# A change to a kernel

A Trainium2 kernel in raw Bass. Each change is traced through the code before it is run; then its result is given, and at the end why.

## The inputs

From the reference program:

~~~python
D_MODEL = 1024
BATCH = 1
SEQ = 512
DEPTH = 2
DEC_BATCH = 8
DEC_SEQ = 1
PAST_LEN = 4096
PAGE_SIZE = 128
D_MIX = D_MODEL
POOL_WIDTH = D_MIX // 4
POOL_WINDOWS = (2, 4, 8, 16)
POOL_GROUPS = len(POOL_WINDOWS)
POOL_GROUP_DIM = POOL_WIDTH // POOL_GROUPS
POOL_STATE = max(POOL_WINDOWS) - 1
MLSTM_WIDTH = D_MIX // 2
MLSTM_HEADS = 4
MLSTM_HEAD_DIM = MLSTM_WIDTH // MLSTM_HEADS
MLSTM_CHUNK = 128
GMLP_WIDTH = D_MIX // 4
GMLP_GROUPS = 4
GMLP_GROUP_DIM = GMLP_WIDTH // GMLP_GROUPS
GMLP_CHUNK = 128
D_IN = POOL_WIDTH + 4 * MLSTM_WIDTH + 2 * MLSTM_HEADS + 2 * GMLP_WIDTH
D_FF = 2816
N_EXPERTS = 8
TOP_K = 2
D_FF_EXPERT = 1408
PLE_DIM = 256
N_DENSE = (DEPTH + 1) // 2
N_MOE = DEPTH // 2
RMS_EPS = 1e-6
kernel_name = "hybrid_pool_mlstm_gmlp_decoder_step"
~~~

The reference program's inputs, by name, type and shape:

~~~text
x_prompt: float32 [1, 512, 1024]
x_sample: float32 [8, 1, 1024]
state_pool: float32 [2, 8, 15, 256]
state_mlstm_C: float32 [2, 8, 4, 128, 128]
state_mlstm_n: float32 [2, 8, 4, 128]
state_mlstm_m: float32 [2, 8, 4]
p_prompt: float32 [2, 1, 512, 256]
p_sample: float32 [2, 8, 1, 256]
norm_mix_pre: float32 [2, 1024]
norm_mix_post: float32 [2, 1024]
norm_ffn_pre: float32 [2, 1024]
norm_ffn_post: float32 [2, 1024]
norm_ple: float32 [2, 1024]
w_in: float32 [2, 1024, 2824]
pool_w: float32 [2, 4, 64, 64]
pool_scale: float32 [2, 256]
mlstm_b_i: float32 [2, 4]
mlstm_b_f: float32 [2, 4]
mlstm_norm_w: float32 [2, 512]
gmlp_norm_w: float32 [2, 256]
gmlp_ws: float32 [2, 4, 128, 128]
gmlp_bs: float32 [2, 4, 128]
w_out: float32 [2, 1024, 1024]
ffn_w_gate: float32 [1, 1024, 2816]
ffn_w_up: float32 [1, 1024, 2816]
ffn_w_down: float32 [1, 2816, 1024]
moe_router_w: float32 [1, 1024, 8]
moe_router_b: float32 [1, 8]
moe_w_gate: float32 [1, 8, 1024, 1408]
moe_w_up: float32 [1, 8, 1024, 1408]
moe_w_down: float32 [1, 8, 1408, 1024]
ple_w_gate: float32 [2, 1024, 1024]
ple_w_proj: float32 [2, 256, 1024]
~~~

## The kernel

This version passes the check below. Parts that the changes do not touch are left out, as marked.

~~~python
import concourse.bass as bass
from concourse import mybir
from contextlib import ExitStack
f32 = mybir.dt.float32
f32r = mybir.dt.float32r
u32 = mybir.dt.uint32
ACT = mybir.ActivationFunctionType
ALU = mybir.AluOpType
AXX = mybir.AxisListType.X
P = 128
DEPTH, DM, SEQ, NB = 2, 1024, 512, 8
TOK = SEQ + NB
HALF = TOK // 2
DC = DM // P
TT = SEQ // P
H, DH = 4, 128
NE, FS = 8, 1408
FCH = FS // P
KMAX = FCH
# ... lines 20 to 27 left out
Z_POOL, Z_Q, Z_K, Z_V, Z_O, Z_GU, Z_GV = 0, 2, 6, 10, 14, 18, 20
WIN_P, WOUT_P, GU_P, DOWN_P, PLE_P = 11, 4, 11, 4, 8
CAP = 160
CAP2 = CAP - P
# ... lines 32 to 34 left out
def win_base(L):
    return 0 if L == 0 else ple_base(0) + PLE_P
def wout_base(L):
    return win_base(L) + WIN_P
def ffn_base(L):
    return wout_base(L) + WOUT_P
def ple_base(L):
    return ffn_base(L) + SLICES[L] * (GU_P + DOWN_P)
# ... lines 43 to 47 left out
def build(nc, A, O):
    ctx = ExitStack()
    with ctx:
        def sb(name, shape, dt=f32):
            return ctx.enter_context(nc.sbuf_tensor(name, shape, dt))
        def sem(name):
            return ctx.enter_context(nc.semaphore(name))
        x = sb("x", [P, DC, TOK])
        with nc.sbuf_tensor("z_before_xg", [P, 8 * TOK], f32), \
                nc.sbuf_tensor("xg", [P, DC, 2, CAP], f32r) as xg:
            pass
        zreg = sb("zreg", [P, 23 * TOK])
# ... lines 60 to 66 left out
        ut = z[:, 17:19]
# ... lines 68 to 73 stand in the diff
                nc.sbuf_tensor("h_lo", [P, DC, TOK], f32r) as h_lo:
            pass
        ra = sb("region_a", [P, 2 * DC * TOK])
# ... lines 77 to 82 stand in the diff
        with nc.sbuf_tensor("gu_hi", [P, FCH, TOK], f32r) as gu_hi, \
                nc.sbuf_tensor("gu_lo", [P, FCH, TOK], f32r) as gu_lo:
            pass
        y_hi = sb("y_hi", [P, DC, TOK], f32r)
        y_lo = sb("y_lo", [P, DC, TOK], f32r)
        rb = sb("region_b", [P, 2 * (FCH - DC) * TOK])
        EXT = PST + SEQ
        with nc.sbuf_tensor("p_hi", [P, 2, TOK], f32r) as p_hi, \
# ... lines 91 to 105 stand in the diff
        bdw = sb("bdw", [P, 2, P])
        gate_b = sb("gate_b", [H, 2, DEPTH])
        sg_b = sb("sg_b", [P, 2, DEPTH, 2])
        bsr = sb("bsr", [4, DEPTH, P])
# ... lines 110 to 186 left out
        xslot = nc.dram_tensor("xslot", ((NE + 1) * CAP, DM), f32).ap()
# ... lines 188 to 194 stand in the diff
        x_in, c_in, w_small = sem("x_in"), sem("c_in"), sem("w_small")
# ... lines 196 to 208 left out
        m_out = sem("m_out")
# ... lines 210 to 232 left out
        yx_t, ys_ok, y_stored, cb_a, cb_b, cb_t, cb_acc = (
            sem(s) for s in ("yx_t", "ys_ok", "y_stored", "cb_a", "cb_b", "cb_t", "cb_acc"))
# ... lines 235 to 237 left out
        yt_t, yt_ev, out_st = sem("yt_t"), sem("yt_ev"), sem("out_st")
# ... lines 239 to 244 stand in the diff
        def _(sp):
            tokp = A["x_prompt"][0].rearrange("(t p) c -> p t c", p=P)
# ... lines 247 to 298 stand in the diff
                    sp.dma_start(O["y_prompt"][0, t * P:(t + 1) * P, :], y_tok[:, t % 2, :]).then_inc(y_st[t % 2], 16)
                else:
                    sp.dma_start(O["y_sample"][:, 0, :], y_tok[0:NB, t % 2, :]).then_inc(y_st[t % 2], 16)
            sp.wait_ge(y_st[0], 16 * 3)
            sp.wait_ge(y_st[1], 16 * 2)
        @block.gpsimd
        def _(pool):
            pool.dma_start(const[:, :], A["shape_constants"]).then_inc(c_in, 16)
# ... lines 307 to 348 left out
            for L in range(DEPTH):
# ... lines 350 to 378 left out
                src = 0
                for g, w in enumerate(WINDOWS):
# ... lines 381 to 386 left out
                    src = 1 - src
# ... lines 388 to 422 left out
                for h in range(H):
                    hn = H * L + h
                    for i in range(TT):
# ... lines 426 to 428 left out
                        pool.affine_select(out=E[:, i % 2, 0:P], in_=E[:, i % 2, 0:P], compare_op=ALU.is_ge, fill=0.0,
                                           base=0, pattern=[[1, P]], channel_multiplier=-1).then_inc(e_mask, 1)
# ... lines 431 to 458 left out
                if L:
# ... lines 460 to 468 left out
                    def load_slots(at):
                        pool.dma_start(xs[:, 0, :], xslot[bass.ds(at, P), :]).then_inc(xs_in, 16)
                        pool.dma_start(xs[0:CAP2, 1, :], xslot[bass.ds(at + P, CAP2), :]).then_inc(xs_in, 16)
                    load_slots(0)
                    with pool.Fori(0, NE) as e:
# ... lines 474 to 481 stand in the diff
                        if t >= 2:
                            pool.wait_ge(cb_b, t - 1)
                        for k in range(2):
                            pool.indirect_dma_start(out=yrow[0:n, t % 2, k, :], out_offset=None, in_=yslot[:, :],
# ... lines 486 to 488 left out
            pool.wait_ge(out_st, 16 * 5 * DEPTH)
            pool.wait_ge(m_out, 16 * 2 * DEPTH)
# ... lines 491 to 493 left out
        def _(pe):
# ... lines 495 to 508 left out
            def norm(N):
                for c in range(DC):
                    pe.wait_ge(sq_ready, N * DC + c + 1)
# ... lines 512 to 523 stand in the diff
                        mm(o, whk, two(rhs_hi[:, k])[:, a], st, False)
                        mm(o, whk, two(rhs_lo[:, k])[:, a], False, False)
                    for a in range(2):
# ... lines 527 to 539 stand in the diff
                pe.wait_ge(gw_lo, L + 1)
# ... lines 541 to 682 left out
                if L:
# ... lines 684 to 710 left out
                    def slots_in(e, k, first=False):
# ... lines 712 to 716 left out
                        nc.tensor.transpose(aux[:, k % 2, P:CAP], xs[0:CAP2, 1, k * P:(k + 1) * P],
                                            ident[0:CAP2, 0:CAP2]).then_inc(xg_t, 1)
                    def rows_out(e, d):
                        pe.wait_ge(pair_free[d % 2], e * (GU_P + DOWN_P) + (ffn_base(1) + GU_P + d // 2 + 1))
                        if d >= 2:
# ... lines 722 to 751 stand in the diff
                            if d:
                                rows_out(e, d - 1)
# ... lines 754 to 760 stand in the diff
                        for a in range(2):
# ... lines 762 to 770 stand in the diff
                        n = P if t < TT else NB
# ... lines 772 to 790 left out
            pe.wait_ge(ple_x, DC * DEPTH)
# ... lines 792 to 799 left out
# ... lines 800 to 829 stand in the diff
# ... lines 830 to 832 left out
            def norm(N, src, ready):
# ... lines 834 to 858 left out
            for L in range(DEPTH):
# ... lines 860 to 868 left out
                act.drain()
                nc.scalar.activation(rows[:, R_F], rows[:, R_F], ACT.Identity, bias=gate_b[:, 1, L:L + 1])
                act.drain()
                nc.scalar.activation(rows[:, R_EM], rows[:, R_F], ACT.Abs)
                act.drain()
                nc.scalar.activation(rows[:, R_EM], rows[:, R_EM], ACT.Exp, scale=-1.0)
                act.drain()
                nc.scalar.activation(rows[:, R_EM], rows[:, R_EM], ACT.Ln, bias=one[0:H]).then_inc(gate_l1, 1)
                def take_z(s, q, i):
# ... lines 878 to 884 stand in the diff
# ... lines 885 to 956 left out
                for h in range(H):
# ... lines 958 to 962 left out
# ... lines 963 to 973 stand in the diff
                    cp(p_hi[:, j, SEQ:TOK], aux[:, 3, 0:NB]).then_inc(p_hi_ok, 1)
                act.wait_ge(pair_free[0], ffn_base(L))
                act.wait_ge(pair_free[1], ffn_base(L))
# ... lines 977 to 979 left out
                if L:
                    act.wait_ge(rt_max, 1)
                    nc.scalar.activation(gwt[:, :, 1], gwt[:, :, 1], ACT.Sigmoid).then_inc(rt_e, 1)
                    act.wait_ge(rt_t, 1)
                    cp(grow[:, 0:SEQ], aux[0:NE, 3, :])
                    act.drain()
                    cp(grow[:, SEQ:TOK], aux[0:NE, 2, 0:NB]).then_inc(rt_row, 1)
# ... lines 987 to 993 stand in the diff
                                act.wait_ge(pe_slab, q * 2 + 1)
                                if slots:
                                    act.wait_ge(pair_free[0], q + 1)
                                    ins = nc.scalar.activation(sg[:, 0:CAP], sg[:, 0:CAP], ACT.Silu)
                                else:
                                    ins = nc.scalar.activation(two(sg), lin[:, 0:2, 0:HALF], ACT.Silu)
                                ins.then_inc(silu_ok, 1)
                            else:
                                act.wait_ge(pair_free[1], q + 1)
                                if slots:
                                    ins = cp(gs[:, bass.ds(i, 1), 0].rearrange("p a t -> p (a t)"), gt[:, 0:CAP])
# ... lines 1005 to 1014 stand in the diff
                        rows_b(e, DC - 1)
                    def rows_b(e, d):
# ... lines 1017 to 1034 stand in the diff
                        if t >= 2:
# ... lines 1036 to 1038 left out
                else:
                    for e in range(SLICES[0]):
                        b = ffn_base(0) + e * (GU_P + DOWN_P)
                        def take_gu0(s, q, i):
                            if s == 0:
                                act.wait_ge(pe_slab, q * 2 + 1)
                                nc.scalar.activation(two(sg), lin[:, 0:2, 0:HALF], ACT.Silu).then_inc(pair_free[0], 1)
# ... lines 1046 to 1053 stand in the diff
                norm(5 * L + 4, x, (x_upd, DC * (2 * L + 1)))
                round_h(3 * L + 2)
                def take_ple(s, q, i):
                    if s == 0:
                        act.wait_ge(pe_slab, q * 2 + 1)
# ... lines 1059 to 1065 stand in the diff
                if t >= 2:
# ... lines 1067 to 1069 left out
        def _(dve):
            def tt(out, a, b, op):
# ... lines 1072 to 1090 stand in the diff
                def scaled(c):
                    stt(ht[:, c % 2], x[:, c], cols[:, w + c:w + c + 1], rn, ALU.mult, ALU.mult).then_inc(ht_ready, 1)
                scaled(0)
                for c in range(DC):
# ... lines 1095 to 1102 left out
                    tt(h_lo[:, c], ht[:, c % 2], h_hi[:, c].bitcast(f32), ALU.subtract).then_inc(h_ready, 1)
# ... lines 1104 to 1108 left out
            def add_rows(t):
                n = P if t < TT else NB
                dve.wait_ge(cb_t, t + 1)
# ... lines 1112 to 1118 stand in the diff
                dve.wait_ge(gw_ok, L + 1)
# ... lines 1120 to 1126 stand in the diff
                tt(rows[:, R_M, SEQ:TOK], tsm[:, :], rows[:, R_IG, SEQ:TOK], ALU.max).then_inc(gate_scan, 1)
                dve.wait_ge(pool_win, L + 1)
                dve.wait_ge(pool_t, L + 1)
                for g, w in enumerate(WINDOWS):
# ... lines 1131 to 1133 left out
                dve.drain()
# ... lines 1135 to 1173 left out
                for h in range(H):
# ... lines 1175 to 1184 left out
                    tt(D[:, h, 0:SEQ], D[:, h, 0:SEQ], aux[:, 3, :], ALU.max).then_inc(nd_max, 1)
# ... lines 1186 to 1192 left out
                dve.wait_ge(y_hi_ok, L + 1)
# ... lines 1194 to 1200 stand in the diff
                    tt(p_lo[:, j, SEQ:TOK], aux[:, 3, 0:NB], p_hi[:, j, SEQ:TOK].bitcast(f32), ALU.subtract).then_inc(p_ok, 1)
# ... lines 1202 to 1205 left out
                if L == 0:
                    nc.vector.tensor_copy(rwh[:, :, :], rwf[:, :, :])
                    dve.drain()
                    tt(rwl[:, :, :], rwf[:, :, :], rwh[:, :, :].bitcast(f32), ALU.subtract).then_inc(rw_lo, 1)
# ... lines 1210 to 1261 left out
                if L:
                    def both(out, s):
                        return nc.vector.tensor_reduce(out, lin[:, 2 * s, 0:2 * CAP].rearrange("p (a t) -> p t a", a=2),
                                                       AXX, ALU.add)
# ... lines 1266 to 1272 stand in the diff
                                if slots:
                                    dve.wait_ge(pe_slab, q * 2 + 1)
                                    both(sg[:, 0:CAP], 0).then_inc(pair_free[0], 1)
                                return
                            dve.wait_ge(pe_slab, q * 2 + 2)
                            if slots:
                                both(gt[:, CAP:2 * CAP], 1)
                                dve.drain()
                            dve.wait_ge(silu_ok, e * GU_P + (i + 1))
                            if slots:
                                tt(gt[:, 0:CAP], sg[:, 0:CAP], gt[:, CAP:2 * CAP], ALU.mult).then_inc(pair_free[1], 1)
# ... lines 1284 to 1289 stand in the diff
                                src, hi, lo = gt, gu_hi[:, bass.ds(i, 1)], gu_lo[:, bass.ds(i, 1)]
# ... lines 1291 to 1300 stand in the diff
                                if d >= 2:
                                    dve.wait_ge(yx_t, e * DC + (d - 1))
                                both(ytb[:, s], s).then_inc(pair_free[s], 1)
                            else:
# ... lines 1305 to 1317 stand in the diff
                        stt(ctok[0:n, t % 2, :], yrow[0:n, t % 2, 1, :], gwt[0:n, t, 1:2], ctok[0:n, t % 2, :], ALU.mult, ALU.add).then_inc(cb_b, 1)
# ... lines 1319 to 1321 left out
                else:
                    for e in range(SLICES[0]):
                        b = ffn_base(0) + e * (GU_P + DOWN_P)
                        def take_gu0(s, q, i):
                            if s == 0:
# ... lines 1327 to 1332 stand in the diff
                               gu_hi[:, bass.ds(i, 1)].rearrange("p a t -> p (a t)").bitcast(f32), ALU.subtract).then_inc(gu_ok, 1)
                        def take_down0(s, q, i):
# ... lines 1335 to 1342 stand in the diff
                make_h(3 * L + 2, 64 + 8 * L)
                def take_ple(s, q, i):
                    if s == 0:
# ... lines 1346 to 1356 stand in the diff
        "ffn_w_up", "ffn_w_down", "moe_router_w", "moe_router_b", "moe_w_gate", "moe_w_up", "moe_w_down",
        "ple_w_gate", "ple_w_proj"]
_OUTS = [("y_prompt", (1, SEQ, DM)), ("y_sample", (NB, 1, DM)),
         ("new_pool_prompt", (DEPTH, 1, PST, 256)), ("new_C_prompt", (DEPTH, 1, H, DH, DH)),
# ... lines 1361 to 1364 left out
def kernel(**inputs):
# ... lines 1366 to 1376 left out
    for g, w in enumerate(WINDOWS):
        rows, j = slice(64 * (g % 2), 64 * (g % 2) + 64), g // 2
# ... lines 1379 to 1381 left out
    arrays, A, O = {}, {}, {}
    for name in _INS + ["shape_constants"]:
        a = np.ascontiguousarray(const if name == "shape_constants" else inputs[name])
        arrays[f"in_{name}"] = a
        A[name] = nc.dram_tensor(f"in_{name}", a.shape, mb.dt.from_np(a.dtype), kind="ExternalInput").ap()
    for name, shape in _OUTS:
        O[name] = nc.dram_tensor(f"out_{name}", shape, mb.dt.float32, kind="ExternalOutput").ap()
# ... lines 1389 to 1391 left out
~~~

## The check

Each version is built for the chip and then run in the instruction-level simulator with its race detector on. The run must end, and the outputs must be finite and agree with the reference within bounds. A version can fail by a data race, a semaphore race, a deadlock, NaN or inf, wrong values, a read of memory that it has not written, or a refusal by the build. The simulator fills memory that was never written with NaN and refuses most reads of bytes that still belong to an earlier tile.

## Change 1, to the kernel above

~~~diff
--- before.py
+++ after.py
@@ -68,6 +68,7 @@
         p_tok = zreg[:, 19 * TOK:19 * TOK + 5 * PLE].rearrange("p (t c) -> p t c", c=PLE)
         gb = z[:, 22]
         xs = zreg[:, 17 * TOK:17 * TOK + 2 * DM].rearrange("p (a c) -> p a c", c=DM)
+        ys0 = zreg[:, 8 * TOK + 2 * DC * CAP:8 * TOK + 2 * DC * CAP + DM]
         x_tok = zreg[:, 0:5 * DM].rearrange("p (t c) -> p t c", c=DM)
         y_tok = zreg[:, 0:2 * DM].rearrange("p (t c) -> p t c", c=DM)
         with nc.sbuf_tensor("h_hi", [P, DC, TOK], f32r) as h_hi, \
@@ -77,6 +78,8 @@
         with nc.sbuf_tensor("gs", [P, FCH, 2, CAP], f32r) as gs:
             pass
         with nc.sbuf_tensor("htok", [P, 5, DM], f32) as htok:
+            pass
+        with nc.sbuf_tensor("rows", [H, 6, TOK], f32) as rows:
             pass
         with nc.sbuf_tensor("yrow", [P, 2, 2, DM], f32) as yrow, nc.sbuf_tensor("ctok", [P, 2, DM], f32) as ctok:
             pass
@@ -91,15 +94,16 @@
                 nc.sbuf_tensor("p_lo", [P, 2, TOK], f32r) as p_lo:
             pass
         rc = sb("region_c", [P, 2, 2, EXT])
-        wst = sb("wst", [P, 2, KMAX * P])
-        whi = sb("whi", [P, 2, KMAX * P], f32r)
-        wlo = sb("wlo", [P, 2, KMAX * P], f32r)
-        with nc.sbuf_tensor("ys", [P, 2, DM], f32) as ys, nc.sbuf_tensor("ytb", [P, 2, CAP], f32) as ytb:
+        with nc.sbuf_tensor("wlo", [P, 4, KMAX * P], f32r) as wlo:
             pass
-        rows = sb("rows", [H, 6, TOK])
+        wst = sb("wst", [P, 4, KMAX * P])
+        whi = sb("whi", [P, 4, KMAX * P], f32r)
+        ytb = sb("ytb", [P, 2, CAP])
         const = sb("const", [P, NCONST])
         cols = sb("cols", [P, 96])
         colrows = ra[0:96, 0:P]
+        with nc.sbuf_tensor("ys1", [P, DM], f32) as ys1:
+            pass
         gwf = sb("gwf", [P, DC * GW + 92])
         gwh = sb("gwh", [P, DC * GW + 92], f32r)
         gwl = sb("gwl", [P, DC * GW + 92], f32r)
@@ -188,7 +192,7 @@
         yslot = nc.dram_tensor("yslot", (NSLOT + 1, DM), f32).ap()
         lin = ctx.enter_context(nc.psum_tensor("lin", [P, 4, 512], f32))
         aux = ctx.enter_context(nc.psum_tensor("aux", [P, 4, 512], f32))
-        staged = [sem("staged0"), sem("staged1")]
+        staged = [sem(f"staged{n}") for n in range(4)]
         hi_done, lo_done = sem("hi_done"), sem("lo_done")
         pe_slab = sem("pe_slab")
         pair_free = [sem("pair_free0"), sem("pair_free1")]
@@ -239,6 +243,25 @@
         y_st = [sem("y_st0"), sem("y_st1")]
         ctx.enter_context(nc.allow_non_contiguous_dma(reason="per-head rows and state columns are a few words each"))
         block = ctx.enter_context(nc.Block())
+        def pair_loop(eng, base, pairs, par, body):
+            turns = (pairs - 1) // 2
+            if isinstance(base, int) and base == 0:
+                body(0, 0, 0)
+                body(1, 1, 1)
+                first = 1
+            else:
+                first = 0
+            if turns - first > 1:
+                with eng.Fori(first, turns) as j:
+                    for a in range(2):
+                        body(j * 2 + (base + a), j * 2 + a, (par + a) % 2)
+                done = 2 * turns
+            else:
+                done = 2 * first
+            for i in range(done, pairs):
+                body(base + i, i, (par + i) % 2)
+        def expert_par(a):
+            return (ffn_base(1) + a * (GU_P + DOWN_P)) % 2
         def kcs(phase):
             return {"win": (8, 8), "wout": (8, 8), "gu": (8, 8), "down": (11, 11), "ple": (8, 2)}[phase]
         @block.sync
@@ -247,52 +270,46 @@
             for t in range(TT):
                 sp.dma_start(x_tok[:, t, :], tokp[:, t, :]).then_inc(x_in, 16)
             sp.dma_start(x_tok[0:NB, TT, :], A["x_sample"][:, 0, :]).then_inc(x_in, 16)
-            def load(q, s, src, kc, n):
-                if not (isinstance(q, int) and q == 0):
-                    sp.wait_ge(hi_done, q * 2 + (s - 1))
-                    sp.wait_ge(lo_done, q * 2 + (s - 1))
-                sp.dma_start(wst[:, s, 0:kc * n].rearrange("p (k n) -> p k n", n=n), src).then_inc(staged[s], 16)
+            def load(q, par, s, src, kc):
+                slot = 2 * par + s
+                if not (isinstance(q, int) and q < 2):
+                    sp.wait_ge(pe_slab, q * 2 + (s - 3))
+                sp.dma_start(wst[:, slot, 0:kc * P].rearrange("p (k n) -> p k n", n=P), src).then_inc(staged[slot], 16)
             def cut(w, c):
                 return w.rearrange("(k p) n -> p k n", p=P)[:, :, bass.ds(c, P)]
+            def loads(base, pairs, par, srcs, kc):
+                def body(q, i, par):
+                    for s in range(2):
+                        load(q, par, s, srcs(s, i), kc[s])
+                pair_loop(sp, base, pairs, par, body)
             for L in range(DEPTH):
-                w_in = A["w_in"][L]
-                b = win_base(L)
-                if L == 0:
-                    for s in range(2):
-                        load(0, s, cut(w_in, s * P), DC, P)
-                with sp.Fori(1 if L == 0 else 0, Z_GU // 2) as i:
-                    for s in range(2):
-                        load(i + b, s, cut(w_in, i * 2 * P + s * P), DC, P)
-                for i in range(Z_GU // 2, WIN_P):
-                    for s in range(2):
-                        load(i + b, s, cut(w_in, (2 * i + s) * P + 2 * H), DC, P)
-                with sp.Fori(0, WOUT_P) as i:
-                    for s in range(2):
-                        load(i + wout_base(L), s, cut(A["w_out"][L], i * 2 * P + s * P), DC, P)
+                b, n_low = win_base(L), Z_GU // 2
+                loads(b, n_low, b % 2, lambda s, i: cut(A["w_in"][L], i * 2 * P + s * P), kcs("win"))
+                loads(b + n_low, WIN_P - n_low, (b + n_low) % 2,
+                      lambda s, i: cut(A["w_in"][L], i * 2 * P + (s * P + Z_GU * P + 2 * H)), kcs("win"))
+                b = wout_base(L)
+                loads(b, WOUT_P, b % 2, lambda s, i: cut(A["w_out"][L], i * 2 * P + s * P), kcs("wout"))
                 if L == 0:
                     for e in range(SLICES[0]):
-                        with sp.Fori(0, GU_P) as i:
-                            for s, w in enumerate(("ffn_w_gate", "ffn_w_up")):
-                                load(i + ffn_base(0) + e * (GU_P + DOWN_P), s, cut(A[w][0], i * P + e * FS), DC, P)
-                        with sp.Fori(0, DOWN_P) as i:
-                            for s in range(2):
-                                load(i + ffn_base(0) + e * (GU_P + DOWN_P) + GU_P, s,
-                                     cut(A["ffn_w_down"][0, e * FS:(e + 1) * FS], i * 2 * P + s * P), FCH, P)
+                        b = ffn_base(0) + e * (GU_P + DOWN_P)
+                        loads(b, GU_P, b % 2,
+                              lambda s, i: cut(A[("ffn_w_gate", "ffn_w_up")[s]][0], i * P + e * FS), kcs("gu"))
+                        loads(b + GU_P, DOWN_P, (b + GU_P) % 2,
+                              lambda s, i: cut(A["ffn_w_down"][0, e * FS:(e + 1) * FS], i * 2 * P + s * P), kcs("down"))
                 else:
-                    with sp.Fori(0, NE) as e:
-                        def expert(w):
-                            return A[w][0][bass.ds(e, 1)].rearrange("a (k p) n -> p (a k) n", p=P)
-                        with sp.Fori(0, GU_P) as i:
-                            for s, w in enumerate(("moe_w_gate", "moe_w_up")):
-                                load(i + (e * (GU_P + DOWN_P) + ffn_base(1)), s,
-                                     expert(w)[:, :, bass.ds(i * P, P)], DC, P)
-                        with sp.Fori(0, DOWN_P) as i:
-                            for s in range(2):
-                                load(i + (e * (GU_P + DOWN_P) + (ffn_base(1) + GU_P)), s,
-                                     expert("moe_w_down")[:, :, bass.ds(i * 2 * P + s * P, P)], FCH, P)
-                with sp.Fori(0, PLE_P) as i:
-                    load(i + ple_base(L), 0, cut(A["ple_w_gate"][L], i * P), DC, P)
-                    load(i + ple_base(L), 1, cut(A["ple_w_proj"][L], i * P), 2, P)
+                    def expert(e, par):
+                        def w(name):
+                            return A[name][0][bass.ds(e, 1)].rearrange("a (k p) n -> p (a k) n", p=P)
+                        b = e * (GU_P + DOWN_P) + ffn_base(1)
+                        loads(b, GU_P, par,
+                              lambda s, i: w(("moe_w_gate", "moe_w_up")[s])[:, :, bass.ds(i * P, P)], kcs("gu"))
+                        loads(b + GU_P, DOWN_P, (par + GU_P) % 2,
+                              lambda s, i: w("moe_w_down")[:, :, bass.ds(i * 2 * P + s * P, P)], kcs("down"))
+                    with sp.Fori(0, NE // 2) as j:
+                        for a in range(2):
+                            expert(j * 2 + a, expert_par(a))
+                b = ple_base(L)
+                loads(b, PLE_P, b % 2, lambda s, i: cut(A[("ple_w_gate", "ple_w_proj")[s]][L], i * P), kcs("ple"))
             for t in range(TT + 1):
                 sp.wait_ge(yt_ev, t + 1)
                 if t < TT:
@@ -474,8 +491,8 @@
                         pool.wait_ge(xg_t, e * DC + DC)
                         load_slots(e * CAP + CAP)
                         pool.wait_ge(ys_ok, e * DC + DC)
-                        pool.dma_start(yslot[bass.ds(e * CAP, P), :], ys[:, 0, :]).then_inc(y_stored, 16)
-                        pool.dma_start(yslot[bass.ds(e * CAP + P, CAP2), :], ys[0:CAP2, 1, :]).then_inc(y_stored, 16)
+                        pool.dma_start(yslot[bass.ds(e * CAP, P), :], ys0).then_inc(y_stored, 16)
+                        pool.dma_start(yslot[bass.ds(e * CAP + P, CAP2), :], ys1[0:CAP2, :]).then_inc(y_stored, 16)
                     pool.wait_ge(y_stored, 32 * (NE + 1))
                     for t in range(5):
                         n = P if t < TT else NB
@@ -512,12 +529,13 @@
                     for a in range(2):
                         last = mm(aux[:, a, 0:HALF], bcol(C_MEAN), two(sq[:, c % 4])[:, a], c == 0, c == DC - 1)
                     last.then_inc(sq_used, 1)
-            def slab(q, s, kc, rhs_hi, rhs_lo):
+            def slab(q, par, s, kc, rhs_hi, rhs_lo):
+                w = 2 * par + s
                 pe.wait_ge(lo_done, q * 2 + (s + 1))
                 if not (isinstance(q, int) and q == 0):
                     pe.wait_ge(pair_free[s], q)
                 for k in range(kc):
-                    whk, wlk = whi[:, s, k * P:(k + 1) * P], wlo[:, s, k * P:(k + 1) * P]
+                    whk, wlk = whi[:, w, k * P:(k + 1) * P], wlo[:, w, k * P:(k + 1) * P]
                     st, en = k == 0, k == kc - 1
                     for a in range(2):
                         o = lin[:, 2 * s + a, 0:HALF]
@@ -527,13 +545,10 @@
                         last = mm(lin[:, 2 * s + a, 0:HALF], wlk, two(rhs_hi[:, k])[:, a], False, en)
                 last.then_inc(pe_slab, 1)
             def stream(base, pairs, kc, rhs):
-                first = 1 if isinstance(base, int) and base == 0 else 0
-                for q in range(first):
+                def body(q, i, par):
                     for s in range(2):
-                        slab(0, s, kc[s], *rhs[s])
-                with pe.Fori(first, pairs) as i:
-                    for s in range(2):
-                        slab(i + base, s, kc[s], *rhs[s])
+                        slab(q, par, s, kc[s], *rhs[s])
+                pair_loop(pe, base, pairs, base % 2, body)
             hh, yy, gg, pp = (h_hi, h_lo), (y_hi, y_lo), (gu_hi, gu_lo), (p_hi, p_lo)
             for L in range(DEPTH):
                 norm(5 * L)
@@ -722,30 +737,32 @@
                             pe.wait_ge(ys_ok, e * DC + (d - 1))
                         nc.tensor.transpose(aux[:, 2 + d % 2, 0:P], ytb[:, d % 2, 0:P], ident)
                         nc.tensor.transpose(aux[0:CAP2, 2 + d % 2, P:2 * P], ytb[:, d % 2, P:CAP], ident).then_inc(yx_t, 1)
-                    def slab_slots(q, s, kc, rhs):
+                    def slab_slots(q, par, s, kc, rhs):
+                        w = 2 * par + s
                         pe.wait_ge(lo_done, q * 2 + (s + 1))
                         pe.wait_ge(pair_free[s], q)
                         for k in range(kc):
-                            whk, wlk = whi[:, s, k * P:(k + 1) * P], wlo[:, s, k * P:(k + 1) * P]
+                            whk, wlk = whi[:, w, k * P:(k + 1) * P], wlo[:, w, k * P:(k + 1) * P]
                             hl = rhs[:, k].rearrange("p a t -> p (a t)")
                             mm(lin[:, 2 * s, 0:2 * CAP], whk, hl, k == 0, False)
                             last = mm(lin[:, 2 * s, 0:NMIN], wlk, hl[:, 0:NMIN], False, k == kc - 1)
                         last.then_inc(pe_slab, 1)
-                    def expert(e, slots):
+                    def expert(e, par, slots):
                         b = e * (GU_P + DOWN_P) + ffn_base(1)
-                        with pe.Fori(0, GU_P) as i:
+                        def gu(q, i, par):
                             for s in range(2):
                                 if slots:
-                                    slab_slots(i + b, s, DC, xg)
+                                    slab_slots(q, par, s, DC, xg)
                                 else:
-                                    slab(i + b, s, DC, h_hi, h_lo)
+                                    slab(q, par, s, DC, h_hi, h_lo)
+                        pair_loop(pe, b, GU_P, par, gu)
                         pe.wait_ge(gu_ok, e * GU_P + GU_P * (SLICES[0] + 1))
                         for d in range(DC):
-                            q = b + (GU_P + d // 2)
+                            q, dpar = b + (GU_P + d // 2), (par + GU_P + d // 2) % 2
                             if slots:
-                                slab_slots(q, d % 2, FCH, gs)
+                                slab_slots(q, dpar, d % 2, FCH, gs)
                             else:
-                                slab(q, d % 2, FCH, gu_hi, gu_lo)
+                                slab(q, dpar, d % 2, FCH, gu_hi, gu_lo)
                             if d == 0:
                                 pe.wait_ge(gb_ok, e + 1)
                             slots_in(e + 1, d)
@@ -754,7 +771,7 @@
                         rows_out(e, DC - 1)
                     for k in range(DC):
                         slots_in(0, k)
-                    with pe.Fori(0, NE) as e:
+                    def run(e, par):
                         fit = pe.value_load(fitu[0:1, bass.ds(e, 1)], min_val=0, max_val=1)
                         pe.wait_ge(xg_ok, e * DC + DC)
                         pe.wait_ge(pk, e + 1)
@@ -762,9 +779,12 @@
                             last = mm(aux[:, a, 0:HALF], pick_e[:, :], two(grow[:, :])[:, a])
                         last.then_inc(gb_mm, 1)
                         with pe.If(fit == 1):
-                            expert(e, True)
+                            expert(e, par, True)
                         with pe.Else():
-                            expert(e, False)
+                            expert(e, par, False)
+                    with pe.Fori(0, NE // 2) as j:
+                        for a in range(2):
+                            run(j * 2 + a, expert_par(a))
                     pe.wait_ge(pair_free[0], ple_base(1))
                     pe.wait_ge(pair_free[1], ple_base(1))
                     for t in range(5):
@@ -800,30 +820,26 @@
         def _(act):
             def cp(out, in_, **k):
                 return nc.scalar.activation(out, in_, ACT.Copy, **k)
-            def split(q, s, kc):
-                act.wait_ge(staged[s], q * 16 + 16)
-                if not (isinstance(q, int) and q == 0):
-                    act.wait_ge(pe_slab, q * 2 + (s - 1))
-                cp(whi[:, s, 0:kc * P], wst[:, s, 0:kc * P]).then_inc(hi_done, 1)
-            def stream(base, pairs, kc, after, take, table=None):
+            def split(q, par, s, kc):
+                slot = 2 * par + s
+                act.wait_ge(staged[slot], (q + (2 - par)) * 8)
+                cp(whi[:, slot, 0:kc * P], wst[:, slot, 0:kc * P]).then_inc(hi_done, 1)
+            def stream(base, pairs, kc, after, take, table=None, par=None):
                 if table is not None:
                     nc.scalar.activation(spare[:, :], epsc[:, :], table)
-                def pair(q, i, nxt):
-                    split(q, 1, kc[1])
-                    take(0, q, i)
-                    if nxt:
-                        split(q + 1, 0, nxt)
-                    take(1, q, i)
-                first = 1 if isinstance(base, int) and base == 0 else 0
-                if first:
-                    pair(0, 0, kc[0])
-                with act.Fori(first, pairs - 1) as i:
-                    pair(i + base, i, kc[0])
-                pair(base + pairs - 1, pairs - 1, after)
+                par = base % 2 if par is None else par
+                def pair(q, i, par, nxt):
+                    for s in range(2):
+                        if nxt:
+                            split(q + 1, 1 - par, s, nxt[s])
+                        take(s, q, i)
+                pair_loop(act, base, pairs - 1, par, lambda q, i, par: pair(q, i, par, kc))
+                pair(base + (pairs - 1), pairs - 1, (par + pairs - 1) % 2, after)
             act.wait_ge(setup_pool, 1)
             act.wait_ge(cols_t, 1)
             cp(cols[:, :], aux[:, 3, 0:96]).then_inc(cols_ok, 1)
-            split(0, 0, DC)
+            for s in range(2):
+                split(0, 0, s, DC)
             for c in range(DC):
                 act.wait_ge(x_t, c + 1)
                 cp(x[:, c, 0:SEQ], aux[:, c % 3, :]).then_inc(x_ok, 1)
@@ -878,7 +894,7 @@
                     act.wait_ge(pe_slab, q * 2 + (s + 1))
                     cp(z[:, bass.ds(i * 2 + s, 1)].rearrange("p a (b c) -> p (a b) c", c=HALF),
                        lin[:, 2 * s:2 * s + 2, 0:HALF]).then_inc(pair_free[s], 1)
-                stream(win_base(L), WIN_P, kcs("win"), kcs("wout")[0], take_z)
+                stream(win_base(L), WIN_P, kcs("win"), kcs("wout"), take_z)
                 act.wait_ge(pair_free[0], wout_base(L))
                 act.wait_ge(pair_free[1], wout_base(L))
                 nc.scalar.activation(z[:, Z_O:Z_O + H], z[:, Z_O:Z_O + H], ACT.Sigmoid).then_inc(sig_o, 1)
@@ -963,11 +979,12 @@
                     rsqrt(hs2[:, 0:TOK], hs1[:, 0:TOK], False).then_inc(hr, 1)
                 act.wait_ge(hy2, H * (L + 1))
                 act.wait_ge(g_y, L + 1)
+                act.wait_ge(m_out, 32 * (L + 1))
                 cp(y_hi[:, 0:2], z[:, Z_POOL:Z_POOL + 2])
                 cp(y_hi[:, 2:6], z[:, Z_O:Z_O + H])
                 cp(y_hi[:, 6:8], z[:, Z_GU:Z_GU + 2]).then_inc(y_hi_ok, 1)
                 act.wait_ge(y_ok, L + 1)
-                stream(wout_base(L), WOUT_P, kcs("wout"), kcs("gu")[0], take_z)
+                stream(wout_base(L), WOUT_P, kcs("wout"), kcs("gu"), take_z)
                 for j in range(2):
                     act.wait_ge(p_t, 2 * L + j + 1)
                     cp(p_hi[:, j, 0:SEQ], aux[:, 2, :])
@@ -987,7 +1004,7 @@
                     def slots_hi(e, k):
                         act.wait_ge(xg_t, e * DC + (k + 1))
                         cp(xg[:, k, 0], aux[:, k % 2, 0:CAP]).then_inc(xg_hi, 1)
-                    def expert(e, slots):
+                    def expert(e, par, slots):
                         b = e * (GU_P + DOWN_P) + ffn_base(1)
                         def take_gu(s, q, i):
                             if s == 0:
@@ -1005,10 +1022,10 @@
                                 else:
                                     ins = cp(gu_hi[:, bass.ds(i, 1)].rearrange("p a t -> p (a t)"), gt)
                                 ins.then_inc(gu_hi_ok, 1)
-                        stream(b, GU_P, kcs("gu"), FCH, take_gu, ACT.Silu)
+                        stream(b, GU_P, kcs("gu"), kcs("down"), take_gu, ACT.Silu, par)
                         for d in range(DC):
                             q, s = b + (GU_P + d // 2), d % 2
-                            split(q + s, 1 - s, FCH if d < DC - 1 else DC)
+                            split(q + 1, (par + GU_P + d // 2 + 1) % 2, s, FCH if d < DC - 2 else DC)
                             slots_hi(e + 1, d)
                             if d:
                                 rows_b(e, d - 1)
@@ -1017,18 +1034,21 @@
                         if d == 0:
                             act.wait_ge(y_stored, e * 32 + 32)
                         act.wait_ge(yx_t, e * DC + (d + 1))
-                        cp(ys[:, :, d * P:(d + 1) * P],
-                           aux[:, 2 + d % 2, 0:2 * P].rearrange("p (a c) -> p a c", c=P)).then_inc(ys_ok, 1)
+                        cp(ys0[:, d * P:(d + 1) * P], aux[:, 2 + d % 2, 0:P])
+                        cp(ys1[0:CAP2, d * P:(d + 1) * P], aux[0:CAP2, 2 + d % 2, P:2 * P]).then_inc(ys_ok, 1)
                     for k in range(DC):
                         slots_hi(0, k)
-                    with act.Fori(0, NE) as e:
+                    def run(e, par):
                         fit = act.value_load(fitu[0:1, bass.ds(e, 1)], min_val=0, max_val=1)
                         act.wait_ge(gb_mm, e + 1)
                         cp(two(gb), aux[:, 0:2, 0:HALF]).then_inc(gb_ok, 1)
                         with act.If(fit == 1):
-                            expert(e, True)
+                            expert(e, par, True)
                         with act.Else():
-                            expert(e, False)
+                            expert(e, par, False)
+                    with act.Fori(0, NE // 2) as j:
+                        for a in range(2):
+                            run(j * 2 + a, expert_par(a))
                     for t in range(5):
                         n = P if t < TT else NB
                         act.wait_ge(y_back[t % 2], 32 * (t // 2 + 1))
@@ -1046,8 +1066,8 @@
                             else:
                                 act.wait_ge(pair_free[1], q + 1)
                                 cp(gu_hi[:, bass.ds(i, 1)].rearrange("p a t -> p (a t)"), gt).then_inc(gu_hi_ok, 1)
-                        stream(b, GU_P, kcs("gu"), kcs("down")[0], take_gu0, ACT.Silu)
-                        stream(b + GU_P, DOWN_P, kcs("down"), DC, lambda s, q, i: None)
+                        stream(b, GU_P, kcs("gu"), kcs("down"), take_gu0, ACT.Silu)
+                        stream(b + GU_P, DOWN_P, kcs("down"), kcs("gu") if e == 0 else kcs("ple"), lambda s, q, i: None)
                 act.wait_ge(pair_free[0], ple_base(L))
                 act.wait_ge(pair_free[1], ple_base(L))
                 norm(5 * L + 3, acc, None)
@@ -1059,7 +1079,7 @@
                         if not (isinstance(i, int) and i == 0):
                             act.wait_ge(pair_free[1], q)
                         nc.scalar.activation(two(sg), lin[:, 0:2, 0:HALF], ACT.Sigmoid).then_inc(pair_free[0], 1)
-                stream(ple_base(L), PLE_P, kcs("ple"), kcs("win")[0] if L < DEPTH - 1 else 0, take_ple, ACT.Sigmoid)
+                stream(ple_base(L), PLE_P, kcs("ple"), kcs("win") if L < DEPTH - 1 else None, take_ple, ACT.Sigmoid)
             for t in range(TT + 1):
                 n = P if t < TT else NB
                 act.wait_ge(yt_t, t + 1)
@@ -1072,19 +1092,20 @@
                 return nc.vector.tensor_tensor(out, a, b, op)
             def stt(out, a, s, b, op0, op1):
                 return nc.vector.scalar_tensor_tensor(out=out, in0=a, scalar=s, in1=b, op0=op0, op1=op1)
-            def split(q, s, kc):
+            def split(q, par, s, kc):
+                slot = 2 * par + s
                 dve.wait_ge(hi_done, q * 2 + (s + 1))
-                tt(wlo[:, s, 0:kc * P], wst[:, s, 0:kc * P], whi[:, s, 0:kc * P].bitcast(f32), ALU.subtract).then_inc(lo_done, 1)
-            def stream(base, pairs, kc, after, take):
-                def pair(q, i, nxt):
-                    split(q, 1, kc[1])
-                    take(0, q, i)
-                    if nxt:
-                        split(q + 1, 0, nxt)
-                    take(1, q, i)
-                with dve.Fori(0, pairs - 1) as i:
-                    pair(i + base, i, kc[0])
-                pair(base + pairs - 1, pairs - 1, after)
+                tt(wlo[:, slot, 0:kc * P], wst[:, slot, 0:kc * P], whi[:, slot, 0:kc * P].bitcast(f32),
+                   ALU.subtract).then_inc(lo_done, 1)
+            def stream(base, pairs, kc, after, take, par=None):
+                par = base % 2 if par is None else par
+                def pair(q, i, par, nxt):
+                    for s in range(2):
+                        if nxt:
+                            split(q + 1, 1 - par, s, nxt[s])
+                        take(s, q, i)
+                pair_loop(dve, base, pairs - 1, par, lambda q, i, par: pair(q, i, par, kc))
+                pair(base + (pairs - 1), pairs - 1, (par + pairs - 1) % 2, after)
             def nothing(s, q, i):
                 pass
             def make_h(N, w, rows_too=False):
@@ -1112,7 +1133,8 @@
                 o = acc[:, :, t * P:t * P + n].rearrange("p (a c) t -> p a c t", a=2)
                 i = lin[:, 2 * (t % 2):2 * (t % 2) + 2, :].rearrange("p a (c t) -> p a c t", t=P)[:, :, :, 0:n]
                 tt(o, o, i, ALU.add).then_inc(cb_acc, 1)
-            split(0, 0, DC)
+            for s in range(2):
+                split(0, 0, s, DC)
             dve.wait_ge(cols_ok, 1)
             dve.wait_ge(x_ok, DC + 1)
             for L in range(DEPTH):
@@ -1120,7 +1142,7 @@
                 tt(gwl[:, :], gwf[:, :], gwh[:, :].bitcast(f32), ALU.subtract).then_inc(gw_lo, 1)
                 dve.wait_ge(r_ready, 5 * L + 1)
                 make_h(3 * L, 8 * L)
-                stream(win_base(L), WIN_P, kcs("win"), kcs("wout")[0], nothing)
+                stream(win_base(L), WIN_P, kcs("win"), kcs("wout"), nothing)
                 dve.wait_ge(gate_lf, L + 1)
                 nc.vector.tensor_tensor_scan(rows[:, R_G, 0:SEQ], rows[:, R_F, 0:SEQ], rows[:, R_A, 0:SEQ], 0.0, ALU.add, ALU.add)
                 nc.vector.tensor_tensor_scan(rows[:, R_M, 0:SEQ], rows[:, R_F, 0:SEQ], rows[:, R_IG, 0:SEQ], 0.0, ALU.add, ALU.max)
@@ -1194,7 +1216,7 @@
                 tt(y_lo[:, 0:2], z[:, Z_POOL:Z_POOL + 2], y_hi[:, 0:2].bitcast(f32), ALU.subtract)
                 tt(y_lo[:, 2:6], z[:, Z_O:Z_O + H], y_hi[:, 2:6].bitcast(f32), ALU.subtract)
                 tt(y_lo[:, 6:8], z[:, Z_GU:Z_GU + 2], y_hi[:, 6:8].bitcast(f32), ALU.subtract).then_inc(y_ok, 1)
-                stream(wout_base(L), WOUT_P, kcs("wout"), kcs("gu")[0], nothing)
+                stream(wout_base(L), WOUT_P, kcs("wout"), kcs("gu"), nothing)
                 for j in range(2):
                     dve.wait_ge(p_hi_ok, 2 * L + j + 1)
                     tt(p_lo[:, j, 0:SEQ], aux[:, 2, :], p_hi[:, j, 0:SEQ].bitcast(f32), ALU.subtract)
@@ -1266,7 +1288,7 @@
                     def slots_lo(e, k):
                         dve.wait_ge(xg_hi, e * DC + (k + 1))
                         tt(xg[:, k, 1], aux[:, k % 2, 0:CAP], xg[:, k, 0].bitcast(f32), ALU.subtract).then_inc(xg_ok, 1)
-                    def expert(e, slots):
+                    def expert(e, par, slots):
                         b = e * (GU_P + DOWN_P) + ffn_base(1)
                         def take_gu(s, q, i):
                             if s == 0:
@@ -1284,6 +1306,7 @@
                                 src, hi, lo = gt[:, 0:CAP], gs[:, bass.ds(i, 1), 0], gs[:, bass.ds(i, 1), 1]
                             else:
                                 dve.wait_ge(gb_ok, e + 1)
+                                dve.drain()
                                 tt(two(gt), two(sg), lin[:, 2:4, 0:HALF], ALU.mult).then_inc(pair_free[0], 1)
                                 dve.drain()
                                 tt(gt, gt, gb, ALU.mult).then_inc(pair_free[1], 1)
@@ -1291,10 +1314,10 @@
                             dve.wait_ge(gu_hi_ok, e * GU_P + (i + (GU_P * SLICES[0] + 1)))
                             tt(lo.rearrange("p a t -> p (a t)"), src, hi.rearrange("p a t -> p (a t)").bitcast(f32),
                                ALU.subtract).then_inc(gu_ok, 1)
-                        stream(b, GU_P, kcs("gu"), FCH, take_gu)
+                        stream(b, GU_P, kcs("gu"), kcs("down"), take_gu, par)
                         for d in range(DC):
                             q, s = b + (GU_P + d // 2), d % 2
-                            split(q + s, 1 - s, FCH if d < DC - 1 else DC)
+                            split(q + 1, (par + GU_P + d // 2 + 1) % 2, s, FCH if d < DC - 2 else DC)
                             slots_lo(e + 1, d)
                             dve.wait_ge(pe_slab, q * 2 + (s + 1))
                             if slots:
@@ -1305,13 +1328,16 @@
                                 tt(two(acc[:, d]), two(acc[:, d]), lin[:, 2 * s:2 * s + 2, 0:HALF], ALU.add).then_inc(pair_free[s], 1)
                     for k in range(DC):
                         slots_lo(0, k)
-                    with dve.Fori(0, NE) as e:
+                    def run(e, par):
                         fit = dve.value_load(fitu[0:1, bass.ds(e, 1)], min_val=0, max_val=1)
                         nc.vector.tensor_copy(pick_e[:, :], ident[0:NE, bass.ds(e, 1)].to_broadcast([NE, P])).then_inc(pk, 1)
                         with dve.If(fit == 1):
-                            expert(e, True)
+                            expert(e, par, True)
                         with dve.Else():
-                            expert(e, False)
+                            expert(e, par, False)
+                    with dve.Fori(0, NE // 2) as j:
+                        for a in range(2):
+                            run(j * 2 + a, expert_par(a))
                     for t in range(5):
                         n = P if t < TT else NB
                         dve.wait_ge(cb_a, t + 1)
@@ -1327,6 +1353,7 @@
                                 return
                             dve.wait_ge(pe_slab, q * 2 + 2)
                             dve.wait_ge(pair_free[0], q + 1)
+                            dve.drain()
                             tt(two(gt), two(sg), lin[:, 2:4, 0:HALF], ALU.mult).then_inc(pair_free[1], 1)
                             dve.wait_ge(gu_hi_ok, i + (GU_P * e + 1))
                             tt(gu_lo[:, bass.ds(i, 1)].rearrange("p a t -> p (a t)"), gt,
@@ -1335,8 +1362,8 @@
                             dve.wait_ge(pe_slab, q * 2 + (s + 1))
                             o = acc[:, bass.ds(i * 2 + s, 1)].rearrange("p a (b c) -> p (a b) c", c=HALF)
                             tt(o, o, lin[:, 2 * s:2 * s + 2, 0:HALF], ALU.add).then_inc(pair_free[s], 1)
-                        stream(b, GU_P, kcs("gu"), kcs("down")[0], take_gu0)
-                        stream(b + GU_P, DOWN_P, kcs("down"), DC, take_down0)
+                        stream(b, GU_P, kcs("gu"), kcs("down"), take_gu0)
+                        stream(b + GU_P, DOWN_P, kcs("down"), kcs("gu") if e == 0 else kcs("ple"), take_down0)
                 dve.wait_ge(r_ready, 5 * L + 4)
                 normed(2 * L + 1, 48 + 8 * L)
                 dve.wait_ge(r_ready, 5 * L + 5)
@@ -1346,11 +1373,12 @@
                         return
                     dve.wait_ge(pe_slab, q * 2 + 2)
                     dve.wait_ge(pair_free[0], q + 1)
+                    dve.drain()
                     tt(two(gt), two(sg), lin[:, 2:4, 0:HALF], ALU.mult).then_inc(pair_free[1], 1)
                     dve.drain()
                     xd = x[:, bass.ds(i, 1)].rearrange("p a t -> p (a t)")
                     tt(xd, xd, gt, ALU.add).then_inc(ple_x, 1)
-                stream(ple_base(L), PLE_P, kcs("ple"), kcs("win")[0] if L < DEPTH - 1 else 0, take_ple)
+                stream(ple_base(L), PLE_P, kcs("ple"), kcs("win") if L < DEPTH - 1 else None, take_ple)
 _INS = ["x_prompt", "x_sample", "state_pool", "state_mlstm_C", "state_mlstm_n", "state_mlstm_m", "p_prompt", "p_sample",
         "norm_mix_pre", "norm_mix_post", "norm_ffn_pre", "norm_ffn_post", "norm_ple", "w_in", "pool_w", "pool_scale",
         "mlstm_b_i", "mlstm_b_f", "mlstm_norm_w", "gmlp_norm_w", "gmlp_ws", "gmlp_bs", "w_out", "ffn_w_gate",
~~~

### Trace

1. Hunks in order.
- Views: `ys0` in zreg; `rows` now overlays the bytes of `y_hi`; `wlo` overlays `wst`; both rings have 4 slots; `ytb` has its own bytes; `ys1` overlays `gwf`/`gwh`/`gwl`.
- `staged` becomes 4 semaphores. `pair_loop` and `expert_par` are new.
- SP: loads wait on `pe_slab`, not on `hi_done`/`lo_done`.
- Pool: stores `ys0` and `ys1`.
- PE: the slab takes its slot from `2 * par + s`; experts run two per loop trip.
- ACT: `split` runs one whole pair ahead; `rows_b` makes two copies; a new `m_out` wait precedes the `y_hi` writes.
- DVE: in-place `split`, a whole pair ahead; three added drains.

2. `pair_loop` by hand. SP win low part: base 0, pairs 9, turns 4. Bodies 0 and 1 run, then `Fori(1, 4)` gives i = 2..7, and the tail gives 8. The high part has base 9, pairs 2, turns 0, and runs i = 0, 1; its column at i=0, s=0 is 18*128+8, as the old `(2*i+s)*P+2*H` at i=9. PE win: pairs 11, turns 5, i = 0, 1, 2..9, 10. ACT and DVE: 10 pairs give 0, 1, 2..7, 8, 9, and then the explicit last pair 10. Four pairs give turns 1, not above 1, so 0..3 are unrolled. PLE on PE gives 0..5 in the loop, then 6 and 7. Every pair runs once.

3. Parity. With SLICES[0] = 2 (2816/1408), the bases are 0, 11, 15, 45, 53, 64, 68 and, after 8*15 pairs, 188. Expert stride 15 flips parity, and `expert_par` gives 0 for a=0 and 1 for a=1. The down pairs use `(par + GU_P + d // 2) % 2`, the same as q mod 2. The split at e=7, d=6 names parity (1+11+3+1)%2 = 0, and 188 is even.

4. Does `staged` count right? `(q + (2 - par)) * 8`: q=0 gives 16, q=2 gives 32; q=1 gives 16, q=3 gives 32. Each slot has one DMA per two pairs. The load of q+2 into a slot waits for PE to finish q, which itself needed `staged` of q; so two DMAs never share one count in flight.

5. Can the load overwrite bytes still in use, now that the `lo_done` wait is gone? `sp.wait_ge(pe_slab, q * 2 + (s - 3))` at q=2, s=0 asks for 1: slab (0,0) finished. At q=2, s=1 it asks for 2; at q=100, s=0 for 197, which is slab (98,0). That slab waited on `lo_done`, DVE on `hi_done`, so ACT's and DVE's reads of `wst` are behind it as well. The old ACT wait on `pe_slab` before writing `whi` is also gone, but `staged` of q+2 follows the load, which follows the slab of q. The chain closes through SP.

6. In place: `wlo` is [P, 4, KMAX*P], allocated and released just before `wst` of the same size, so both names have the same start and strides. DVE subtracts elementwise onto its own first input after `hi_done`, so ACT has already read the slot. It is two SBUF inputs starting at partition 0, and an identical rather than shifted overlap.

7. Pipeline deadlock? In pair q ACT does split(q+1,0), take 0, split(q+1,1), take 1, and DVE does the same. Split(q+1) needs a load that needs slab q-1, whose `lo_done` came from pair q-2's splits and whose `pair_free` came from q-2's takes. Slab q needs only `lo_done` of q and takes of q-1. In the slot branch ACT's Silu waits on DVE's `both`, which waits on ACT's split(q+1,0), already issued ahead of it. At start SP loads q=0 with no wait, and `split(0, 0, s, DC)` needs only that load. No cycle.

8. Widths. At d=6, 7 the expert splits DC = 8 blocks for the next pair. For e=7 that is PLE, whose s=1 load writes only 2 blocks. Are blocks 2..7 unwritten? No: slot 1 earlier held 8- and 11-block slabs, so the bytes are finite old `wlo`, ordered through `staged`. PE reads only k=0, 1. Every other `after` pair matches its load, including `kcs("gu") if e == 0 else kcs("ple")`.

9. `rows` over `y_hi`: 6*520*4 = 12480 bytes against 16640. The output DMA may still read `rows` when `y_hi` is written; `act.wait_ge(m_out, 32 * (L + 1))` closes that, the count agreeing with Pool's `16 * 2 * DEPTH`. The per-head uses end before `hy2` reaches H*(L+1). For layer 1, ACT has passed `pair_free` of the layer-0 down pairs, so PE is done with `gu_hi` in those bytes. The issuing of `m_out`, and any Pool write to `rows`, are left out.

10. `ys0` covers zreg floats 6720..7744: `xg` ends at 4160+2560 = 6720 and `xs` starts at 8840. `gb` is at 11440. The views in lines 60 to 66 are left out, so `sg` and `gt` cannot be placed. `ys1` needs 1024 floats over three tensors of DC*GW+92; GW is left out. It is only written in layer 1's experts, after the gate matmuls, on 32 partitions. The printed neighbours behind `gwl` (`bdw`, `gate_b`, `sg_b`, `bsr`) carry mixer-style names.

11. `rows_b`: does one increment cover two copies? It sits on the second; the Trainium skill's ScalarE queue is strict FIFO, and the same idiom serves `y_hi_ok` over three copies. The second reads `aux[0:CAP2, ...]`, exactly what the transpose writes, and ACT may read PSUM. The reuse wait at d==0, `y_stored >= e * 32 + 32`, is unchanged, and Pool stores both parts after `ys_ok`.

12. `ytb` in the branch without slots: PE transposes it though DVE did not write it there. If expert 0 did not fit and no left-out line wrote it, it would be unwritten. The old bytes lay under `rows`, which has only 4 partitions, and the old version passed with the same transposes and the same inputs; this is likely no new exposure.

13. DVE hazards: the gap once filled by a split between `take` calls has moved; the drains before `tt(two(gt), ...)` cover the rewrite of `gt` after its last read. `sg` is rewritten by ACT after `pair_free[1]`.

14. Space: rings go from 33792 to 45056 bytes, `rows` gives back 12480, `ytb` adds 1280: net +64 bytes. The total cannot be formed. Two more semaphores are a small addition.

15. No printed line yields a fault. The riskiest access is `y_hi` over `rows`, closed by the `m_out` wait; next is the slot reload, closed by the `pe_slab` wait. What remains open is the overlays against left-out views. The forecast is a pass.

Verdict before the run: it passes the check (chance of passing: 76 in 100).

### Result

The version read memory that it had not written, or went out of bounds.

~~~text
RuntimeError: Attempt to read data for sbuf tensor wst (id: 27) accessed memory that's potentially conflicting with
  - wlo (line 97, 
~~~

## Trying a fix

The message, cut after "wlo (line 97,", says that a read through `wst` met bytes conflicting with `wlo`, which the change laid over `wst`. Expert 7's last split names PLE pair 188, s=1, slot 1. Its load writes `kcs("ple")[1]` = 2 blocks, but `FCH if d < DC - 2 else DC` makes ACT and then DVE read 8. Blocks 2..7 were last written as `wlo` by DVE. Step 8 reached this access but wrongly cleared it, because the bytes are finite. The expert loop must not fix this width: the next pair is either 8 or 2 blocks wide. Deferring the s=1 split past odd experts lets the next trip take 8 and the loop's exit take 2, on both engines, keeping the order of the counts.

~~~diff
--- before.py
+++ after.py
@@ -831,5 +831,5 @@
                 def pair(q, i, par, nxt):
                     for s in range(2):
-                        if nxt:
+                        if nxt and nxt[s]:
                             split(q + 1, 1 - par, s, nxt[s])
                         take(s, q, i)
@@ -985,5 +985,5 @@
                 cp(y_hi[:, 6:8], z[:, Z_GU:Z_GU + 2]).then_inc(y_hi_ok, 1)
                 act.wait_ge(y_ok, L + 1)
-                stream(wout_base(L), WOUT_P, kcs("wout"), kcs("gu"), take_z)
+                stream(wout_base(L), WOUT_P, kcs("wout"), kcs("gu") if L == 0 else (DC, 0), take_z)
                 for j in range(2):
                     act.wait_ge(p_t, 2 * L + j + 1)
@@ -1026,5 +1026,6 @@
                         for d in range(DC):
                             q, s = b + (GU_P + d // 2), d % 2
-                            split(q + 1, (par + GU_P + d // 2 + 1) % 2, s, FCH if d < DC - 2 else DC)
+                            if d < DC - 1 or par == expert_par(0):
+                                split(q + 1, (par + GU_P + d // 2 + 1) % 2, s, FCH if d < DC - 2 else DC)
                             slots_hi(e + 1, d)
                             if d:
@@ -1040,4 +1041,6 @@
                         slots_hi(0, k)
                     def run(e, par):
+                        if par == expert_par(0):
+                            split(e * (GU_P + DOWN_P) + ffn_base(1), par, 1, DC)
                         fit = act.value_load(fitu[0:1, bass.ds(e, 1)], min_val=0, max_val=1)
                         act.wait_ge(gb_mm, e + 1)
@@ -1050,4 +1053,5 @@
                         for a in range(2):
                             run(j * 2 + a, expert_par(a))
+                    split(ple_base(1), ple_base(1) % 2, 1, kcs("ple")[1])
                     for t in range(5):
                         n = P if t < TT else NB
@@ -1102,5 +1106,5 @@
                 def pair(q, i, par, nxt):
                     for s in range(2):
-                        if nxt:
+                        if nxt and nxt[s]:
                             split(q + 1, 1 - par, s, nxt[s])
                         take(s, q, i)
@@ -1217,5 +1221,5 @@
                 tt(y_lo[:, 2:6], z[:, Z_O:Z_O + H], y_hi[:, 2:6].bitcast(f32), ALU.subtract)
                 tt(y_lo[:, 6:8], z[:, Z_GU:Z_GU + 2], y_hi[:, 6:8].bitcast(f32), ALU.subtract).then_inc(y_ok, 1)
-                stream(wout_base(L), WOUT_P, kcs("wout"), kcs("gu"), nothing)
+                stream(wout_base(L), WOUT_P, kcs("wout"), kcs("gu") if L == 0 else (DC, 0), nothing)
                 for j in range(2):
                     dve.wait_ge(p_hi_ok, 2 * L + j + 1)
@@ -1318,5 +1322,6 @@
                         for d in range(DC):
                             q, s = b + (GU_P + d // 2), d % 2
-                            split(q + 1, (par + GU_P + d // 2 + 1) % 2, s, FCH if d < DC - 2 else DC)
+                            if d < DC - 1 or par == expert_par(0):
+                                split(q + 1, (par + GU_P + d // 2 + 1) % 2, s, FCH if d < DC - 2 else DC)
                             slots_lo(e + 1, d)
                             dve.wait_ge(pe_slab, q * 2 + (s + 1))
@@ -1330,4 +1335,6 @@
                         slots_lo(0, k)
                     def run(e, par):
+                        if par == expert_par(0):
+                            split(e * (GU_P + DOWN_P) + ffn_base(1), par, 1, DC)
                         fit = dve.value_load(fitu[0:1, bass.ds(e, 1)], min_val=0, max_val=1)
                         nc.vector.tensor_copy(pick_e[:, :], ident[0:NE, bass.ds(e, 1)].to_broadcast([NE, P])).then_inc(pk, 1)
@@ -1339,4 +1346,5 @@
                         for a in range(2):
                             run(j * 2 + a, expert_par(a))
+                    split(ple_base(1), ple_base(1) % 2, 1, kcs("ple")[1])
                     for t in range(5):
                         n = P if t < TT else NB
~~~

Every split now reads exactly the blocks its load wrote, so no `wst` read reaches bytes left to `wlo`. ACT and DVE still perform one split per slab in the same order, so `hi_done` and `lo_done` keep their meaning. A deferred split waits only on a load behind an already finished slab, so no cycle is expected; space is unchanged. The remaining risk is a later fault among the overlays, such as `ys1`, or a hazard exposed by moving a split. Chance of passing: 80 in 100.

The patched version passed the check.

The patched version passed, which confirms the width fault and shows that no second one stops this check; it was not run on a chip. The patch cures the fault, because the stale read is gone. It gives up the lookahead of one `s = 1` split after each odd expert and after layer 1's `wout`. "Waits only on a load" is false for DVE: its deferred split waits on `hi_done`.

## Why change 1 failed

The check "refuses most reads of bytes that still belong to an earlier tile", whatever their values. Before the change `wlo` had its own bytes, the d = 7 lookahead reached only the next pair's slab 0, 8 blocks wide, and the stream split PLE's slab 1 with `kc[1]`.

By the code a chip's values would not suffer (not run): the load follows `pe_slab`, and PE uses only k = 0 and 1 of that slab. Only the checker objects.

The trace in hindsight. Step 8 went wrong. It found the exact place, `s=1 load writes only 2 blocks`, and closed it with "the bytes are finite old `wlo`". That answers NaN and wrong values, but not the check's rule on bytes of an earlier tile. Step 6 had already established that `wlo` and `wst` are two tensors on the same bytes, so "old `wlo`" was itself the refusal. Comparing, for slot 1 at pairs 186 and 188, the blocks written under each name with the blocks read would have shown it.

Step 15's "No printed line yields a fault" falls with it. The recounted parities, semaphore values and ring bytes of the other steps stand, and the patched version, which keeps them, passes.

To carry over. When two tensors are laid over the same bytes and a split is moved a pair ahead, compare the width each read takes with the width the last load of that slot wrote, at every phase boundary. Under this check, most reads of stale bytes left under the other name are refused even if the bytes are finite and unused.
